# A change to a kernel

A Trainium2 kernel in Tile for eight cores. Each change is traced through the code before it is run; then its result is given, and at the end why.

## The inputs

From the reference program:

~~~python
D_MODEL = 1024
BATCH = 1
SEQ = 1024
DEPTH = 1
CHUNK = 64
MIX_WIDTH = D_MODEL
POOL_WIDTH = MIX_WIDTH // 2
POOL_WINDOWS = (2, 4, 8, 16)
POOL_GROUPS = len(POOL_WINDOWS)
POOL_GROUP_DIM = POOL_WIDTH // POOL_GROUPS
HGRN_WIDTH = MIX_WIDTH - POOL_WIDTH
HGRN_EXPAND = 128
HGRN_HEADS = HGRN_WIDTH // HGRN_EXPAND
HGRN_DK = HGRN_EXPAND
HGRN_DV = HGRN_WIDTH // HGRN_HEADS
IN_COLS = POOL_WIDTH + 4 * HGRN_WIDTH
D_FF = 2816
CONV_WIDTH = 3
LN_EPS = 1e-5
RMS_EPS = 1e-6
ALPHA = (2.0 * DEPTH) ** 0.25
BETA = (8.0 * DEPTH) ** -0.25
kernel_name = "hymba_pool_hgrn2_deepnorm_block"
_first_inputs = setup_float32
_narrow_inputs = setup_float32
~~~

The reference program's inputs, by name, type and shape, before any split over the cores:

~~~text
x: bfloat16 [1, 1024, 1024]
w_in: bfloat16 [1, 1024, 2560]
pool_w: bfloat16 [1, 4, 128, 128]
pool_scale: bfloat16 [1, 512]
hgrn_lb: bfloat16 [2, 512]
hgrn_gnorm: bfloat16 [1, 128]
w_out: bfloat16 [1, 1024, 1024]
ln1_g: bfloat16 [1, 1024]
ln1_b: bfloat16 [1, 1024]
w_up: bfloat16 [1, 1024, 5632]
conv_w: bfloat16 [1, 3, 5632]
conv_b: bfloat16 [1, 5632]
w_down: bfloat16 [1, 2816, 1024]
ln2_g: bfloat16 [1, 1024]
ln2_b: bfloat16 [1, 1024]
~~~

## The kernel

This version passes the check below. Lines that stand in the diff are not repeated here, as marked.

~~~python
import numpy as np
import ml_dtypes
from concourse import mybir
import concourse.bass as bass
from concourse.kernels.custom_comms.mesh import tile_mesh_allgather_device, tile_mesh_alltoall_device
A = mybir.ActivationFunctionType
O = mybir.AluOpType
BF = mybir.dt.bfloat16
F32 = mybir.dt.float32
U16 = mybir.dt.uint16
ds = bass.ds
G8 = [list(range(8))]
ALPHA = 2.0 ** 0.25
WINDOWS = (2, 4, 8, 16)
NLEV = 5
FLOOR = 1.2e-7
def input_shard_spec():
    return {}
def _global_consts():
    t = np.arange(128)
    tau = t[:, None]
    tt = t[None, :]
# ... lines 23 to 30 stand in the diff
        r = s0 + H - 1
        mats.append(np.where(tt > r, span(r, tt), span(tt, r)))
# ... lines 33 to 43 stand in the diff
    for c in range(8):
        h, j = c // 2, c % 2
        w = WINDOWS[h]
        tau, tt = t[:, None], t[None, :]
        band = ((tau <= tt) & (tau > tt - w)).astype(np.float32)
        diag = band / w - np.eye(128)
        first = band / np.minimum(tt + 1, w) - np.eye(128)
        cross = ((tau - 128) > tt - w).astype(np.float32) / w
        halo = np.zeros((128, 128), np.float32)
        halo[:16] = cross[112:]
        out[c, :, 0:128] = first if j == 0 else diag
        out[c, :, 128:256] = diag
        out[c, :, 256:384] = cross
        out[c, :, 384:512] = 0.0 if j == 0 else halo
        out[c, :, 512:640] = halo
    return out.astype(ml_dtypes.bfloat16)
def _flags():
    f = np.zeros((8, 128, 2), np.float32)
    for c in range(8):
        f[c, :, 0] = c % 2
    return f
def kernel(tc, ins, outs):
    nc = tc.nc
    V, S, G, T = nc.vector, nc.scalar, nc.gpsimd, nc.tensor
    D = nc.sync
    pid = nc.partition_id()
    h = nc.snap(pid // 2)
    j = nc.snap(pid % 2)
    x, w_in = ins["x"], ins["w_in"]
    gc_d = nc.inline_tensor(_global_consts(), name="gconst")
    cc_d = nc.inline_tensor(_core_consts(), name="cconst")
    fl_d = nc.inline_tensor(_flags(), name="fconst")
    from contextlib import ExitStack
    with ExitStack() as es:
# ... lines 78 to 110 stand in the diff
        S.dma_start(out=prm[3:4, :], in_=ins["pool_scale"][:, ds(h * 128, 128)])
# ... lines 112 to 153 stand in the diff
            n = 128 if m < 2 else 96
            T.transpose(pp[0:n, 16 + 8 * m:24 + 8 * m], cw[:, 128 * m:128 * m + n], ident[0:8, 0:8])
        prmT = cp.tile([128, 40], F32, name="prmT")
        V.memset(prmT[:], 0.0)
        V.tensor_copy(out=prmT[:, 0:12], in_=pp[:, 0:12])
        V.tensor_copy(out=prmT[:, 16:32], in_=pp[:, 16:32])
        V.tensor_copy(out=prmT[0:96, 32:40], in_=pp[0:96, 32:40])
# ... lines 161 to 288 stand in the diff
            V.tensor_tensor(out=x8k[:], in0=kT[:], in1=E[:, 0, 256:512], op=O.mult)
            lev = [(x8k, x8q)]
            for li, H in enumerate((8, 16, 32, 64)):
                X = wp.tile([128, 256], BF, name=f"X{H}", bufs=1)
                Ev = E[:, 1 + li // 2, 256 * (li % 2):256 * (li % 2) + 256].rearrange("p (n s i) -> p n s i", s=2, i=H)
                Xv = X[:].rearrange("p (n s i) -> p n s i", s=2, i=H)
                V.tensor_tensor(out=Xv[:, :, 0], in0=kT[:].rearrange("p (n s i) -> p n s i", s=2, i=H)[:, :, 0], in1=Ev[:, :, 0], op=O.mult)
                V.tensor_tensor(out=Xv[:, :, 1], in0=q2[:].rearrange("p (n s i) -> p n s i", s=2, i=H)[:, :, 1], in1=Ev[:, :, 1], op=O.mult)
                lev.append((X, X))
            qP = wp.tile([128, 256], BF, name="qP", bufs=1)
            V.tensor_tensor(out=qP[:], in0=q2[:], in1=E[:, 3, 0:256], op=O.mult)
            kS = wp.tile([128, 128], BF, name="kS", bufs=1)
# ... lines 301 to 306 stand in the diff
                pl = ps.tile([128, 2, 128], F32, name="pl", tag="s1", bufs=4)
                a_, b_ = lev[l]
                for b in range(2):
                    T.matmul(pl[:, b], lhsT=a_[:, 128 * b:128 * b + 128], rhs=b_[:, 128 * b:128 * b + 128], start=True, stop=True)
                V.copy_predicated(out=P[:], mask=mask(l), data=pl[:])
            p2 = ps.tile([128, 128], F32, name="p2", tag="s1", bufs=4)
# ... lines 313 to 318 stand in the diff
            T.matmul(pd[:, 1], lhsT=xp[:, 1], rhs=ccst[:, 128:256], start=True, stop=False)
            T.matmul(pd[:, 1], lhsT=xp[:, 0], rhs=ccst[:, 256:384], start=False, stop=True)
            dT = wp.tile([128, 2, 128], BF, name="dT", bufs=1)
            S.copy(out=dT[:], in_=pd[:])
            py = ps.tile([128, 256], F32, name="py", tag="s1", bufs=4)
            T.matmul(py[:], lhsT=pw[:], rhs=dT[:].rearrange("p b t -> p (b t)"), start=True, stop=True)
            ysend = wp.tile([128, 8, 2, 64], BF, name="ysend")
# ... lines 326 to 331 stand in the diff
            sin = wp.tile([128, 128], BF, name="sin")
            dd = wp.tile([128, 1], F32, name="dd")
            if w == 0:
                V.tensor_scalar(out=sin[:], in0=s0, scalar1=flg[:, 0:1], scalar2=None, op0=O.mult)
                V.tensor_tensor(out=dd[:], in0=sv2[:, 1, 128:129], in1=sv2[:, 1, 129:130], op=O.add)
                ss = wp.tile([128, 128], F32, name="ss")
                V.scalar_tensor_tensor(out=ss[:], in0=s0, scalar=dd[:], in1=s1, op0=O.mult, op1=O.add)
                st_state["S"] = ss
            else:
                ss = st_state["S"]
                V.scalar_tensor_tensor(out=dd[:], in0=sv2[:, 0, 128:129], scalar=-1.0, in1=sv2[:, 0, 129:130], op0=O.add, op1=O.add)
                t1 = wp.tile([128, 128], F32, name="t1s", bufs=1)
                V.scalar_tensor_tensor(out=t1[:], in0=ss[:], scalar=dd[:], in1=s0, op0=O.mult, op1=O.add)
                V.scalar_tensor_tensor(out=sin[:], in0=t1[:], scalar=flg[:, 0:1], in1=ss[:], op0=O.mult, op1=O.add)
            po = ps.tile([128, 256], F32, name="po", tag="s1", bufs=4)
            T.matmul(po[:, 0:128], lhsT=v[:, 0], rhs=P[:, 0], start=True, stop=False)
            T.matmul(po[:, 0:128], lhsT=sin[:], rhs=qP[:, 0:128], start=False, stop=True)
            T.matmul(po[:, 128:256], lhsT=v[:, 1], rhs=P[:, 1], start=True, stop=False)
            T.matmul(po[:, 128:256], lhsT=v[:, 0], rhs=P2[:], start=False, stop=False)
            T.matmul(po[:, 128:256], lhsT=sin[:], rhs=qt[:], start=False, stop=True)
            o2 = wp.tile([128, 256], BF, name="o2", bufs=1)
            S.activation(out=o2[:], in_=po[:], func=A.Square)
            pm = ps.tile([128, 256], F32, name="pm", tag="s1", bufs=4)
            T.matmul(pm[:], lhsT=ones_m, rhs=o2[:], start=True, stop=True)
            lr = wp.tile([128, 256], F32, name="lr", bufs=1)
            S.activation(out=lr[:], in_=pm[:], func=A.Ln, scale=1.0 / 128, bias=eps[:, 0:1])
            rs = wp.tile([128, 256], F32, name="rs", bufs=1)
            S.activation(out=rs[:], in_=lr[:], func=A.Exp, scale=-0.5)
            t2 = wp.tile([128, 256], BF, name="t2", bufs=1)
            V.tensor_tensor(out=t2[:], in0=po[:], in1=rs[:], op=O.mult)
# ... lines 362 to 375 stand in the diff
            V.tensor_tensor(out=q[:, 0:2], in0=pr[:, 0], in1=pr[:, 1], op=O.add)
            V.tensor_tensor(out=q[:, 2:3], in0=pr[:, 0, 0:1], in1=pr[:, 1, 0:1], op=O.subtract)
# ... lines 378 to 397 stand in the diff
                T.transpose(pz[:, k], zn[:, 128 * k:128 * k + 128], ident)
            for k in range(4):
                V.tensor_scalar(out=hs[:, k], in0=pz[:, k], scalar1=prmT[:, 4 + k:5 + k], scalar2=prmT[:, 8 + k:9 + k], op0=O.mult, op1=O.add)
            hT = wp.tile([128, 8, 4, 128], BF, name="hT", tag="big8")
            tile_mesh_allgather_device(tc, hT[:].rearrange("p r k t -> p r (k t)"), hs[:].rearrange("p k t -> p (k t)"), "R p f -> S p R f", replica_groups=G8, stream="h")
            hr = wp.tile([128, 512], BF, name="hr", bufs=1)
# ... lines 404 to 418 stand in the diff
                        c_, k = kt // 4, kt % 4
                        rhs = hT[:, :, k, :].rearrange("p (b c) (j i) -> p c j b i", c=2, j=2)[:, c_]
                        T.matmul(pu[:n, :], lhsT=w_up[:, part, kt, 128 * m:128 * m + n], rhs=rhs, start=kt == 0, stop=kt == 7)
                    u = wp.tile([128, 514], BF, name="u", bufs=3)
                    if w == 0:
                        G.memset(u[:n, 0:2], 0.0)
                    else:
                        G.tensor_copy(out=u[:n, 0:2], in_=tails[m, part][:n, :])
                    S.copy(out=u[:n, 2:514], in_=pu[:n, :])
                    if w == 0:
                        tl = cp.tile([128, 2], BF, name=f"tl{m}{part}")
                        G.tensor_copy(out=tl[:n, :], in_=u[:n, 512:514])
                        tails[m, part] = tl
# ... lines 432 to 464 stand in the diff
            V.tensor_tensor(out=ob[:], in0=o1[:], in1=rowB[:, 3], op=O.add)
            oall = wp.tile([128, 8, 512], BF, name="oall", tag="big8")
            tile_mesh_allgather_device(tc, oall[:], ob[:], "R p f -> S p R f", replica_groups=G8, stream="o")
# ... lines 468 to 478 stand in the diff
~~~

## The check

Each version is built for the chip and then run in the instruction-level simulator with its race detector on. The run must end, and the outputs must be finite and agree with the reference within bounds. A version can fail by a data race, a semaphore race, a deadlock, NaN or inf, wrong values, a read of memory that it has not written, or a refusal by the build. The simulator fills memory that was never written with NaN and refuses most reads of bytes that still belong to an earlier tile. Tile gives a tile its slot at its first write; tiles of one tag take their slots in the order in which the code first writes them, while other ready work may be reordered; a deadlock over slots is found when the kernel is built.

## Change 1, to the kernel above

~~~diff
--- before.py
+++ after.py
@@ -23,8 +23,7 @@
     def span(lo, hi):
         return ((tau > lo) & (tau <= hi)).astype(np.float32)
     r8 = (tt // 8) * 8 + 3
-    a8 = span(r8, tt) - span(tt, r8)
-    mats = [a8, -a8]
+    mats = [np.eye(128, dtype=np.float32), span(r8, tt) - span(tt, r8)]
     masks = [((tau // 8 == tt // 8) & (tau <= tt)).astype(np.float32)]
     for H in (8, 16, 32, 64):
         s0 = (tt // (2 * H)) * 2 * H
@@ -33,11 +32,8 @@
         masks.append(((tau >= s0) & (tau <= r) & (tt > r)).astype(np.float32))
     mats.append((tau <= tt).astype(np.float32))
     mats.append((tau > tt).astype(np.float32))
-    mats.append(np.ones((128, 128), np.float32))
-    mats.append(np.eye(128, dtype=np.float32))
-    mats.append((tau > tt).T.astype(np.float32).T)
     return np.concatenate(mats + masks, axis=1).astype(ml_dtypes.bfloat16)
-NMAT = 11
+NMAT = 8
 def _core_consts():
     out = np.zeros((8, 128, 5 * 128), np.float32)
     t = np.arange(128)
@@ -78,33 +74,32 @@
         cp = es.enter_context(tc.sbuf_pool(name="cp", bufs=1))
         wp = es.enter_context(tc.sbuf_pool(name="wp", bufs=2))
         ps = es.enter_context(tc.psum_pool(name="ps", bufs=1))
-        xin, xh = [], []
-        def load_x(w):
-            a = cp.tile([128, 2, 1024], BF, name=f"xin{w}")
-            D.dma_start(out=a[:], in_=x[0, ds(j * 256 + 512 * w, 256), :].rearrange("(b p) d -> p b d", p=128))
-            b = cp.tile([16, 1024], BF, name=f"xh{w}")
-            off = j * 240 if w == 0 else j * 256 + 496
-            D.dma_start(out=b[:], in_=x[0, ds(off, 16), :])
-            xin.append(a)
-            xh.append(b)
-        wi = {}
-        def load_win(nm, base, dst=None):
-            t_ = cp.tile([128, 8, 128], BF, name=f"w_{nm}") if dst is None else dst
-            ap = t_[:] if dst is None else dst
-            D.dma_start(out=ap, in_=w_in[0].rearrange("(k p) n -> p k n", p=128)[:, :, ds(h * 128 + base, 128)])
-            wi[nm] = t_
+        xin = [cp.tile([128, 2, 1024], BF, name=f"xin{w}") for w in range(2)]
+        xh = [cp.tile([16, 1024], BF, name=f"xh{w}") for w in range(2)]
         gcst = cp.tile([128, (NMAT + NLEV) * 128], BF, name="gcst")
+        w_f = cp.tile([128, 8, 128], BF, name="w_f")
+        w_qg = cp.tile([128, 8, 256], BF, name="w_qg")
         w_ix = cp.tile([128, 8, 256], BF, name="w_ix")
-        load_x(0)
-        load_win("f", 1024)
-        D.dma_start(out=gcst[:], in_=gc_d[:, :])
-        load_win("q", 512)
-        load_win("i", 1536, w_ix[:, :, 0:128])
-        load_win("xp", 0, w_ix[:, :, 128:256])
-        load_win("g", 2048)
-        flg = cp.tile([128, 2], F32, name="flg")
         lbB = cp.tile([128, 2, 128], BF, name="lbB")
         prm = cp.tile([12, 128], BF, name="prm")
+        flg = cp.tile([128, 2], F32, name="flg")
+        ccst = cp.tile([128, 5 * 128], BF, name="ccst")
+        pw = cp.tile([128, 128], BF, name="pw")
+        cw = cp.tile([8, 352], BF, name="cw")
+        w_out = cp.tile([128, 8, 512], BF, name="w_outt")
+        xres = cp.tile([128, 2, 512], BF, name="xres")
+        w_up = cp.tile([128, 2, 8, 352], BF, name="w_upt")
+        rowB = cp.tile([128, 4, 512], BF, name="rowB")
+        w_dn = cp.tile([128, 8, 3, 512], BF, name="w_dnt")
+        wiv = w_in[0].rearrange("(k p) n -> p k n", p=128)
+        def load_win(dst, base):
+            D.dma_start(out=dst, in_=wiv[:, :, ds(h * 128 + base, 128)])
+        def load_x(w):
+            off = j * 240 if w == 0 else j * 256 + 496
+            for b in range(2):
+                D.dma_start(out=xin[w][:, b], in_=x[0, ds(j * 256 + 512 * w + 128 * b, 128), :])
+            D.dma_start(out=xh[w][:], in_=x[0, ds(off, 16), :])
+        S.dma_start(out=gcst[:, 0:128], in_=gc_d[:, 0:128])
         S.dma_start(out=lbB[:], in_=ins["hgrn_lb"][:, ds(h * 128, 128)].unsqueeze(0).to_broadcast([128, 2, 128]))
         S.dma_start(out=prm[0:2, :], in_=ins["hgrn_lb"][:, ds(h * 128, 128)])
         S.dma_start(out=prm[2:3, :], in_=ins["hgrn_gnorm"][:, :])
@@ -112,42 +107,54 @@
         S.dma_start(out=prm[4:8, :], in_=ins["ln1_g"][0, ds(j * 512, 512)].rearrange("(k p) -> k p", p=128))
         S.dma_start(out=prm[8:12, :], in_=ins["ln1_b"][0, ds(j * 512, 512)].rearrange("(k p) -> k p", p=128))
         S.dma_start(out=flg[:], in_=fl_d[ds(pid, 1), :, :].rearrange("o p f -> (o p) f"))
-        ccst = cp.tile([128, 5 * 128], BF, name="ccst")
-        S.dma_start(out=ccst[:], in_=cc_d[ds(pid, 1), :, :].rearrange("o p f -> (o p) f"))
-        pw = cp.tile([128, 128], BF, name="pw")
-        S.dma_start(out=pw[:], in_=ins["pool_w"][0, ds(h, 1), :, :].rearrange("o p f -> (o p) f"))
-        cw = cp.tile([8, 352], BF, name="cw")
+        load_x(0)
+        load_win(w_f[:], 1024)
+        load_win(w_qg[:, :, 0:128], 512)
+        D.dma_start(out=gcst[:, 128:], in_=gc_d[:, 128:])
+        load_win(w_ix[:, :, 0:128], 1536)
+        load_win(w_qg[:, :, 128:256], 2048)
+        load_win(w_ix[:, :, 128:256], 0)
+        D.dma_start(out=ccst[:], in_=cc_d[ds(pid, 1), :, :].rearrange("o p f -> (o p) f"))
+        D.dma_start(out=pw[:], in_=ins["pool_w"][0, ds(h, 1), :, :].rearrange("o p f -> (o p) f"))
+        load_x(1)
         for part in range(2):
-            S.dma_start(out=cw[4 * part:4 * part + 3, :], in_=ins["conv_w"][0, :, ds(pid * 352 + 2816 * part, 352)])
-            S.dma_start(out=cw[4 * part + 3:4 * part + 4, :], in_=ins["conv_b"][:, ds(pid * 352 + 2816 * part, 352)])
-        load_x(1)
-        w_out = cp.tile([128, 8, 512], BF, name="w_outt")
-        D.dma_start(out=w_out[:], in_=ins["w_out"][0].rearrange("(k p) n -> p k n", p=128)[:, :, ds(j * 512, 512)])
-        xres = cp.tile([128, 2, 512], BF, name="xres")
+            D.dma_start(out=cw[4 * part:4 * part + 3, :], in_=ins["conv_w"][0, :, ds(pid * 352 + 2816 * part, 352)])
+            D.dma_start(out=cw[4 * part + 3:4 * part + 4, :], in_=ins["conv_b"][:, ds(pid * 352 + 2816 * part, 352)])
+        bulk = []
+        def bulk_load(out, in_, lag=2):
+            i_ = D.dma_start(out=out, in_=in_)
+            if len(bulk) >= lag:
+                tc.add_manual_dep(i_.ins, bulk[-lag].ins.name, mybir.DependencyInfo(mybir.DependencyClass.Sync, mybir.DependencyReason.DATA), reason="pace bulk loads")
+            bulk.append(i_)
+        wov = ins["w_out"][0].rearrange("(k p) n -> p k n", p=128)
+        for k in range(0, 8, 4):
+            bulk_load(w_out[:, k:k + 4], wov[:, k:k + 4, ds(j * 512, 512)])
         for w in range(2):
             for jj in range(2):
-                D.dma_start(out=xres[64 * jj:64 * jj + 64, w, :], in_=x[0, ds(h * 64 + 512 * w + 256 * jj, 64), ds(j * 512, 512)])
-        w_up = cp.tile([128, 2, 8, 352], BF, name="w_upt")
-        for part in range(2):
-            D.dma_start(out=w_up[:, part], in_=ins["w_up"][0].rearrange("(k p) n -> p k n", p=128)[:, :, ds(pid * 352 + 2816 * part, 352)])
-        rowB = cp.tile([128, 4, 512], BF, name="rowB")
+                bulk_load(xres[64 * jj:64 * jj + 64, w, :], x[0, ds(h * 64 + 512 * w + 256 * jj, 64), ds(j * 512, 512)])
+        wuv = ins["w_up"][0].rearrange("(k p) n -> p k n", p=128)
+        for k in range(0, 8, 4):
+            for part in range(2):
+                bulk_load(w_up[:, part, k:k + 4], wuv[:, k:k + 4, ds(pid * 352 + 2816 * part, 352)])
         for k, nm in enumerate(("ln1_g", "ln1_b", "ln2_g", "ln2_b")):
-            D.dma_start(out=rowB[:, k, :], in_=ins[nm][:, ds(j * 512, 512)].to_broadcast([128, 512]))
-        w_dn = cp.tile([128, 8, 3, 512], BF, name="w_dnt")
+            bulk_load(rowB[:, k, :], ins[nm][:, ds(j * 512, 512)].to_broadcast([128, 512]))
         wdv = ins["w_down"][0].rearrange("(r f) n -> f r n", f=352)
-        for m in range(3):
-            n = 128 if m < 2 else 96
-            D.dma_start(out=w_dn[:n, :, m, :], in_=wdv[128 * m:128 * m + n, :, ds(j * 512, 512)])
+        for r in range(0, 8, 4):
+            for m in range(3):
+                n = 128 if m < 2 else 96
+                bulk_load(w_dn[:n, r:r + 4, m, :], wdv[128 * m:128 * m + n, r:r + 4, ds(j * 512, 512)])
         def mat(k, n=1):
             return gcst[:, k * 128:(k + n) * 128]
-        ident = mat(9)
-        ones_m = mat(8)
+        ident = mat(0)
+        ones_t = cp.tile([128, 128], BF, name="ones_t")
+        V.memset(ones_t[:], 1.0)
+        ones_m = ones_t[:]
         def mask(l):
             return gcst[:, (NMAT + l) * 128:(NMAT + l + 1) * 128].bitcast(U16).unsqueeze(1).to_broadcast([128, 2, 128])
         eps = cp.tile([128, 3], F32, name="eps")
         V.memset(eps[:, 0:1], 1e-6)
         V.memset(eps[:, 1:2], 1e-5)
-        S.preload_act_table_set("gelu_apprx_tanh_and_others")
+        S.preload_act_table_set("natural_log_exp_and_others")
         pp = ps.tile([128, 64], BF, name="pp", tag="m", bufs=1)
         T.transpose(pp[:, 0:12], prm[:, :], ident[0:12, 0:12])
         for m in range(3):
@@ -161,128 +168,145 @@
         def cvp(m, part, k):
             n = 128 if m < 2 else 96
             return prmT[0:n, 16 + 8 * m + 4 * part + k:16 + 8 * m + 4 * part + k + 1]
-        a2 = cp.tile([128, 4], F32, name="a2")
-        V.tensor_tensor(out=a2[:, 0:1], in0=prmT[:, 0:1], in1=prmT[:, 1:2], op=O.subtract)
-        S.activation(out=a2[:, 1:2], in_=a2[:, 0:1], func=A.Tanh, scale=0.5)
-        V.tensor_scalar(out=a2[:, 2:3], in0=a2[:, 1:2], scalar1=-0.25, scalar2=0.25, op0=O.mult, op1=O.add)
-        V.tensor_scalar(out=a2[:, 3:4], in0=a2[:, 1:2], scalar1=0.25, scalar2=-0.25, op0=O.mult, op1=O.add)
-        a2B = cp.tile([128, 4, 128], F32, name="a2B")
-        V.tensor_tensor(out=a2B[:, 0], in0=lbB[:, 0], in1=lbB[:, 1], op=O.subtract)
-        S.activation(out=a2B[:, 1], in_=a2B[:, 0], func=A.Tanh, scale=0.5)
-        V.tensor_scalar(out=a2B[:, 2], in0=a2B[:, 1], scalar1=-0.25, scalar2=0.25, op0=O.mult, op1=O.add)
-        V.tensor_scalar(out=a2B[:, 3], in0=a2B[:, 1], scalar1=0.25, scalar2=0.75 + FLOOR, op0=O.mult, op1=O.add)
-        gn = cp.tile([128, 1], F32, name="gn")
-        V.tensor_scalar(out=gn[:], in0=prmT[:, 2:3], scalar1=0.5, scalar2=None, op0=O.mult)
+        lq = cp.tile([128, 6], F32, name="lq")
+        V.tensor_tensor(out=lq[:, 0:1], in0=prmT[:, 0:1], in1=prmT[:, 1:2], op=O.subtract)
+        V.tensor_scalar(out=lq[:, 1:2], in0=lq[:, 0:1], scalar1=40.0, scalar2=None, op0=O.min)
+        S.activation(out=lq[:, 2:3], in_=lq[:, 1:2], func=A.Exp)
+        S.activation(out=lq[:, 3:4], in_=lq[:, 2:3], func=A.Ln, bias=1.0)
+        V.tensor_scalar(out=lq[:, 4:5], in0=lq[:, 3:4], scalar1=-1.0, scalar2=None, op0=O.mult)
+        l1mlb = lq[:, 4:5]
+        lr_ = cp.tile([128, 4, 128], F32, name="lrow")
+        lbr = cp.tile([128, 2, 128], F32, name="lbr")
+        V.tensor_tensor(out=lr_[:, 0], in0=lbB[:, 1], in1=lbB[:, 0], op=O.subtract)
+        V.tensor_scalar(out=lr_[:, 1], in0=lr_[:, 0], scalar1=40.0, scalar2=None, op0=O.min)
+        S.activation(out=lr_[:, 2], in_=lr_[:, 1], func=A.Exp)
+        S.activation(out=lr_[:, 3], in_=lr_[:, 2], func=A.Ln, bias=1.0)
+        S.activation(out=lbr[:, 0], in_=lr_[:, 3], func=A.Exp, scale=-1.0)
+        lw_ = cp.tile([128, 3, 128], F32, name="lw_")
+        V.tensor_scalar(out=lw_[:, 0], in0=lr_[:, 0], scalar1=-1.0, scalar2=40.0, op0=O.mult, op1=O.min)
+        S.activation(out=lw_[:, 1], in_=lw_[:, 0], func=A.Exp)
+        S.activation(out=lw_[:, 2], in_=lw_[:, 1], func=A.Ln, bias=1.0)
+        S.activation(out=lbr[:, 1], in_=lw_[:, 2], func=A.Exp, scale=-1.0)
+        lbRow, omlRow = lbr[:, 0], lbr[:, 1]
         def bc2(ap):
             return ap.unsqueeze(1).to_broadcast([128, 2, 128])
         st_state = {}
-        def stage1(w):
+        def stage1(w, res):
             xT = wp.tile([128, 8, 272], BF, name="xT")
+            pts = []
             for b in range(2):
                 pt = ps.tile([128, 8, 128], BF, name="pt", tag="s1", bufs=4)
                 for k in range(8):
                     T.transpose(pt[:, k, :], xin[w][:, b, 128 * k:128 * k + 128], ident)
                 V.tensor_copy(out=xT[:, 0:4, 16 + 128 * b:144 + 128 * b], in_=pt[:, 0:4])
                 S.copy(out=xT[:, 4:8, 16 + 128 * b:144 + 128 * b], in_=pt[:, 4:8])
+            pf = ps.tile([128, 2, 128], F32, name="pf", tag="s1", bufs=4)
+            for b in range(2):
+                for k in range(8):
+                    T.matmul(pf[:, b], lhsT=xT[:, k, 16 + 128 * b:144 + 128 * b], rhs=w_f[:, k], start=k == 0, stop=k == 7)
+            fc = wp.tile([128, 2, 128], F32, name="fc", bufs=1)
+            V.tensor_scalar(out=fc[:], in0=pf[:], scalar1=-40.0, scalar2=None, op0=O.max)
+            e1 = wp.tile([128, 2, 128], F32, name="e1", bufs=1)
+            S.activation(out=e1[:], in_=fc[:], func=A.Exp, scale=-1.0)
+            L1 = wp.tile([128, 2, 128], F32, name="L1", bufs=1)
+            S.activation(out=L1[:], in_=e1[:], func=A.Ln, bias=1.0)
+            le = wp.tile([128, 2, 128], F32, name="le", bufs=1)
+            V.tensor_tensor(out=le[:], in0=e1[:], in1=bc2(lbRow), op=O.mult)
+            L2 = le
+            S.activation(out=L2[:], in_=le[:], func=A.Ln, bias=1.0)
+            sn = wp.tile([128, 2, 128], F32, name="sn", bufs=1)
+            G.tensor_tensor(out=sn[:], in0=fc[:], in1=L1[:], op=O.add)
+            lh = wp.tile([128, 2, 128], BF, name="lh", bufs=1)
+            V.tensor_tensor(out=lh[:], in0=L2[:], in1=L1[:], op=O.subtract)
+            yield
+            pfT = ps.tile([128, 256], F32, name="pfT", tag="s1", bufs=4)
+            for k in range(8):
+                T.matmul(pfT[:], lhsT=w_f[:, k], rhs=xT[:, k, 16:272], start=k == 0, stop=k == 7)
+            fcT = wp.tile([128, 256], F32, name="fcT", bufs=1)
+            V.tensor_scalar(out=fcT[:], in0=pfT[:], scalar1=-40.0, scalar2=None, op0=O.max)
+            pqg = ps.tile([128, 2, 256], F32, name="pqg", tag="s1", bufs=4)
+            for z in range(2):
+                for k in range(8):
+                    T.matmul(pqg[:, z], lhsT=w_qg[:, k, 128 * z:128 * z + 128], rhs=xT[:, k, 16:272], start=k == 0, stop=k == 7)
+            eT = wp.tile([128, 256], F32, name="eT", bufs=1)
+            S.activation(out=eT[:], in_=fcT[:], func=A.Exp, scale=-1.0)
+            LT = eT
+            S.activation(out=LT[:], in_=eT[:], func=A.Ln, bias=1.0)
+            sT = wp.tile([128, 256], F32, name="sT", bufs=1)
+            G.tensor_tensor(out=sT[:], in0=fcT[:], in1=LT[:], op=O.add)
+            kT = wp.tile([128, 256], BF, name="kT", bufs=1)
+            S.activation(out=kT[:], in_=sT[:], func=A.Exp, scale=-1.0, bias=l1mlb)
+            qc = wp.tile([128, 512], F32, name="qc", bufs=1)
+            V.tensor_scalar(out=qc[:], in0=pqg[:].rearrange("p z t -> p (z t)"), scalar1=-40.0, scalar2=None, op0=O.max)
+            S.activation(out=qc[:], in_=qc[:], func=A.Exp, scale=-1.0)
+            S.activation(out=qc[:], in_=qc[:], func=A.Ln, bias=1.0)
+            S.activation(out=qc[:], in_=qc[:], func=A.Exp, scale=-1.0)
+            qs = qc[:].rearrange("p (z t) -> p z t", z=2)
+            q2 = wp.tile([128, 256], BF, name="q2", bufs=1)
+            V.tensor_tensor(out=q2[:], in0=pqg[:, 0], in1=qs[:, 0], op=O.mult)
+            gate = wp.tile([128, 256], BF, name="gate")
+            V.scalar_tensor_tensor(out=gate[:], in0=pqg[:, 1], scalar=prmT[:, 2:3], in1=qs[:, 1], op0=O.mult, op1=O.mult)
+            yield
             pth = ps.tile([128, 8, 16], BF, name="pth", tag="s1", bufs=4)
             for k in range(8):
                 T.transpose(pth[:, k, :], xh[w][:, 128 * k:128 * k + 128], ident[0:16, 0:16])
             V.tensor_copy(out=xT[:, :, 0:16], in_=pth[:])
-            pf = ps.tile([128, 2, 128], F32, name="pf", tag="s1", bufs=4)
-            for b in range(2):
-                for k in range(8):
-                    T.matmul(pf[:, b], lhsT=xT[:, k, 16 + 128 * b:144 + 128 * b], rhs=wi["f"][:, k], start=k == 0, stop=k == 7)
-            tf = wp.tile([128, 2, 128], F32, name="tf", bufs=1)
-            S.activation(out=tf[:], in_=pf[:], func=A.Tanh, scale=0.5)
-            def projT(nm):
-                p = ps.tile([128, 256], F32, name="pT", tag="s1", bufs=4)
-                for k in range(8):
-                    T.matmul(p[:], lhsT=wi[nm][:, k], rhs=xT[:, k, 16:272], start=k == 0, stop=k == 7)
-                return p
-            pfT = projT("f")
-            tfT = wp.tile([128, 256], F32, name="tfT", bufs=1)
-            S.activation(out=tfT[:], in_=pfT[:], func=A.Tanh, scale=0.5)
-            kT = wp.tile([128, 256], BF, name="kT", bufs=1)
-            V.tensor_scalar(out=kT[:], in0=tfT[:], scalar1=a2[:, 3:4], scalar2=a2[:, 2:3], op0=O.mult, op1=O.add)
-            mf = wp.tile([128, 2, 128], F32, name="mf", bufs=1)
-            V.tensor_tensor(out=mf[:], in0=tf[:], in1=bc2(a2B[:, 2]), op=O.mult)
-            fg = wp.tile([128, 2, 128], F32, name="fg", bufs=1)
-            V.tensor_tensor(out=fg[:], in0=mf[:], in1=bc2(a2B[:, 3]), op=O.add)
-            kn = wp.tile([128, 2, 128], F32, name="kn", bufs=1)
-            G.tensor_tensor(out=kn[:], in0=bc2(a2B[:, 2]), in1=mf[:], op=O.subtract)
-            pqT = projT("q")
-            tq = wp.tile([128, 256], F32, name="tq", bufs=1)
-            S.activation(out=tq[:], in_=pqT[:], func=A.Tanh, scale=0.5)
-            q2 = wp.tile([128, 256], BF, name="q2", bufs=1)
-            V.scalar_tensor_tensor(out=q2[:], in0=tq[:], scalar=1.0, in1=pqT[:], op0=O.add, op1=O.mult)
-            pgT = projT("g")
-            tg = wp.tile([128, 256], F32, name="tg", bufs=1)
-            S.activation(out=tg[:], in_=pgT[:], func=A.Tanh, scale=0.5)
-            gg = wp.tile([128, 256], F32, name="gg", bufs=1)
-            V.scalar_tensor_tensor(out=gg[:], in0=tg[:], scalar=1.0, in1=pgT[:], op0=O.add, op1=O.mult)
-            gate = wp.tile([128, 256], BF, name="gate")
-            G.tensor_scalar(out=gate[:], in0=gg[:], scalar1=gn[:], scalar2=None, op0=O.mult)
             pix = ps.tile([128, 2, 256], F32, name="pix", tag="s1", bufs=4)
-            for b in range(2):
-                for k in range(8):
-                    T.matmul(pix[:, b], lhsT=xT[:, k, 16 + 128 * b:144 + 128 * b], rhs=w_ix[:, k], start=k == 0, stop=k == 7)
-            v = wp.tile([128, 2, 128], BF, name="v", bufs=1)
-            S.activation(out=v[:], in_=pix[:, :, 0:128], func=A.Copy, scale=0.5)
-            xp = wp.tile([128, 2, 128], BF, name="xp", bufs=1)
-            S.copy(out=xp[:], in_=pix[:, :, 128:256])
+            for z in range(2):
+                for b in range(2):
+                    for k in range(8):
+                        T.matmul(pix[:, z, 128 * b:128 * b + 128], lhsT=xT[:, k, 16 + 128 * b:144 + 128 * b], rhs=w_ix[:, k, 128 * z:128 * z + 128], start=k == 0, stop=k == 7)
+            vx = wp.tile([128, 4, 128], BF, name="vx", bufs=1)
+            V.tensor_copy(out=vx[:].rearrange("p a b -> p (a b)"), in_=pix[:].rearrange("p a b -> p (a b)"))
+            v, xp = vx[:, 0:2], vx[:, 2:4]
             pxh = ps.tile([16, 128], F32, name="pxh", tag="s1", bufs=4)
             for k in range(8):
                 T.matmul(pxh[:], lhsT=xT[:, k, 0:16], rhs=w_ix[:, k, 128:256], start=k == 0, stop=k == 7)
             xph = wp.tile([16, 128], BF, name="xph")
-            S.copy(out=xph[:], in_=pxh[:])
-            lf = wp.tile([128, 2, 128], F32, name="lf", bufs=1)
-            S.preload_act_table_set("natural_log_exp_and_others")
-            S.activation(out=lf[:], in_=fg[:], func=A.Ln)
-            lh = wp.tile([128, 2, 128], BF, name="lh", bufs=1)
-            V.tensor_copy(out=lh[:], in_=lf[:])
-            ll = wp.tile([128, 2, 128], BF, name="ll", bufs=1)
-            V.tensor_tensor(out=ll[:], in0=lf[:], in1=lh[:], op=O.subtract)
-            E = wp.tile([128, 4, 512], BF, name="E", bufs=1)
-            for bank in range(4):
-                pe = ps.tile([128, 2, 2, 128], F32, name="pe", tag="s1", bufs=4)
-                if bank < 3:
-                    for b in range(2):
-                        for z, l in enumerate((lh, ll)):
-                            T.matmul(pe[:, :, b, :], lhsT=l[:, b], rhs=mat(2 * bank, 2).rearrange("p (l t) -> p l t", l=2), start=z == 0, stop=z == 1)
-                else:
-                    for b in range(2):
-                        for z, l in enumerate((lh, ll)):
-                            T.matmul(pe[:, 0, b, :], lhsT=l[:, b], rhs=mat(6), start=z == 0, stop=z == 1)
-                    for z, l in enumerate((lh, ll)):
-                        T.matmul(pe[:, 1, 0, :], lhsT=l[:, 0], rhs=mat(7), start=z == 0, stop=z == 1)
-                    for z, l in enumerate((lh, ll)):
-                        T.matmul(pe[:, 1, 1, :], lhsT=l[:, 1], rhs=mat(6), start=z == 0, stop=False)
-                    for z, l in enumerate((lh, ll)):
-                        T.matmul(pe[:, 1, 1, :], lhsT=l[:, 0], rhs=ones_m, start=False, stop=z == 1)
-                S.activation(out=E[:, bank], in_=pe[:].rearrange("p l b t -> p (l b t)"), func=A.Exp)
-                if bank == 3:
-                    snd = wp.tile([128, 130], BF, name="snd")
-                    dt_ = wp.tile([128, 1], F32, name="dt_")
-                    S.activation(out=dt_[:], in_=pe[:, 1, 1, 127:128], func=A.Exp)
-                    V.tensor_copy(out=snd[:, 128:129], in_=dt_[:])
-                    V.tensor_tensor(out=snd[:, 129:130], in0=dt_[:], in1=snd[:, 128:129], op=O.subtract)
+            V.tensor_copy(out=xph[:], in_=pxh[:])
             pn = ps.tile([128, 2, 128], F32, name="pn", tag="s1", bufs=4)
-            for z, l in enumerate((lh, ll)):
-                T.matmul(pn[:, 0], lhsT=mat(10), rhs=l[:, 0], start=z == 0, stop=False)
-            for z, l in enumerate((lh, ll)):
-                T.matmul(pn[:, 0], lhsT=ones_m, rhs=l[:, 1], start=False, stop=z == 1)
-            for z, l in enumerate((lh, ll)):
-                T.matmul(pn[:, 1], lhsT=mat(10), rhs=l[:, 1], start=z == 0, stop=z == 1)
-            en = wp.tile([128, 2, 128], F32, name="en", bufs=1)
-            S.activation(out=en[:], in_=pn[:], func=A.Exp)
+            T.matmul(pn[:, 0], lhsT=mat(7), rhs=lh[:, 0], start=True, stop=False)
+            T.matmul(pn[:, 0], lhsT=ones_m, rhs=lh[:, 1], start=False, stop=True)
+            T.matmul(pn[:, 1], lhsT=mat(7), rhs=lh[:, 1], start=True, stop=True)
+            pd1 = ps.tile([128, 2], F32, name="pd1", tag="s1", bufs=4)
+            T.matmul(pd1[:, 0:1], lhsT=lh[:, 0], rhs=ones_t[:, 0:1], start=True, stop=False)
+            T.matmul(pd1[:, 0:1], lhsT=lh[:, 1], rhs=ones_t[:, 0:1], start=False, stop=True)
+            dn = wp.tile([128, 2, 128], F32, name="dn", bufs=1)
+            V.tensor_tensor(out=dn[:], in0=pn[:], in1=sn[:], op=O.subtract)
+            en = dn
+            S.activation(out=en[:], in_=dn[:], func=A.Exp)
             kh = wp.tile([128, 2, 128], BF, name="kh", bufs=1)
-            V.tensor_tensor(out=kh[:], in0=kn[:], in1=en[:], op=O.mult)
+            V.tensor_tensor(out=kh[:], in0=en[:], in1=bc2(omlRow), op=O.mult)
+            snd = wp.tile([128, 130], BF, name="snd")
+            dt_ = wp.tile([128, 1], F32, name="dt_")
+            S.activation(out=dt_[:], in_=pd1[:, 0:1], func=A.Exp)
+            V.tensor_copy(out=snd[:, 128:129], in_=dt_[:])
+            V.tensor_tensor(out=snd[:, 129:130], in0=dt_[:], in1=snd[:, 128:129], op=O.subtract)
             pS = ps.tile([128, 128], F32, name="pS", tag="s1", bufs=4)
             for b in range(2):
                 T.matmul(pS[:], lhsT=kh[:, b], rhs=v[:, b], start=b == 0, stop=b == 1)
             V.tensor_copy(out=snd[:, 0:128], in_=pS[:])
             srv = wp.tile([128, 8, 130], BF, name="srv")
             tile_mesh_allgather_device(tc, srv[:], snd[:], "R p f -> S p R f", replica_groups=G8, stream="st")
+            yield
+            E = wp.tile([128, 4, 512], BF, name="E", bufs=1)
+            pe = ps.tile([128, 2, 128], F32, name="pe", tag="s1", bufs=4)
+            for b in range(2):
+                T.matmul(pe[:, b, :], lhsT=lh[:, b], rhs=mat(1), start=True, stop=True)
+            S.activation(out=E[:, 0, 0:256], in_=pe[:].rearrange("p b t -> p (b t)"), func=A.Exp)
+            S.activation(out=E[:, 0, 256:512], in_=pe[:].rearrange("p b t -> p (b t)"), func=A.Exp, scale=-1.0)
+            for bank in range(1, 4):
+                pe = ps.tile([128, 2, 2, 128], F32, name="pe", tag="s1", bufs=4)
+                if bank < 3:
+                    for b in range(2):
+                        T.matmul(pe[:, :, b, :], lhsT=lh[:, b], rhs=mat(2 * bank, 2).rearrange("p (l t) -> p l t", l=2), start=True, stop=True)
+                else:
+                    for b in range(2):
+                        T.matmul(pe[:, 0, b, :], lhsT=lh[:, b], rhs=mat(6), start=True, stop=True)
+                    T.matmul(pe[:, 1, 0, :], lhsT=lh[:, 0], rhs=mat(7), start=True, stop=True)
+                    T.matmul(pe[:, 1, 1, :], lhsT=lh[:, 1], rhs=mat(6), start=True, stop=False)
+                    T.matmul(pe[:, 1, 1, :], lhsT=lh[:, 0], rhs=ones_m, start=False, stop=True)
+                S.activation(out=E[:, bank], in_=pe[:].rearrange("p l b t -> p (l b t)"), func=A.Exp)
             x8q = wp.tile([128, 256], BF, name="x8q", bufs=1)
             V.tensor_tensor(out=x8q[:], in0=q2[:], in1=E[:, 0, 0:256], op=O.mult)
             x8k = wp.tile([128, 256], BF, name="x8k", bufs=1)
@@ -301,6 +325,7 @@
             V.tensor_tensor(out=kS[:], in0=kT[:, 0:128], in1=E[:, 3, 256:384], op=O.mult)
             qt = wp.tile([128, 128], BF, name="qt", bufs=1)
             V.tensor_tensor(out=qt[:], in0=q2[:, 128:256], in1=E[:, 3, 384:512], op=O.mult)
+            yield
             P = wp.tile([128, 2, 128], BF, name="P")
             G.memset(P[:], 0.0)
             for l in range(NLEV):
@@ -313,6 +338,7 @@
             T.matmul(p2[:], lhsT=kS[:], rhs=qP[:, 128:256], start=True, stop=True)
             P2 = wp.tile([128, 128], BF, name="P2", bufs=1)
             S.copy(out=P2[:], in_=p2[:])
+            yield
             pd = ps.tile([128, 2, 128], F32, name="pd", tag="s1", bufs=4)
             T.matmul(pd[:, 0], lhsT=xp[:, 0], rhs=ccst[:, 0:128] if w == 0 else ccst[:, 128:256], start=True, stop=False)
             T.matmul(pd[:, 0], lhsT=xph[:], rhs=ccst[0:16, 384:512] if w == 0 else ccst[0:16, 512:640], start=False, stop=True)
@@ -326,6 +352,7 @@
             def dup(ap):
                 return ap.rearrange("p (b i) -> p b i", b=4).unsqueeze(2).to_broadcast([128, 4, 2, 64])
             V.tensor_scalar(out=ysend[:, :, 0, :].rearrange("p (b c) i -> p b c i", c=2), in0=dup(py[:]), scalar1=prmT[:, 3:4], scalar2=None, op0=O.mult)
+            yield
             sv2 = wp.tile([128, 2, 130], BF, name="sv2")
             V.tensor_copy(out=sv2[:], in_=srv[:, ds(2 * h, 2), :])
             s0, s1 = sv2[:, 0, 0:128], sv2[:, 1, 0:128]
@@ -362,14 +389,16 @@
             V.tensor_tensor(out=ysend[:, :, 1, :].rearrange("p (b c) i -> p b c i", c=2), in0=dup(t2[:]), in1=dup(gate[:]), op=O.mult)
             yrv = wp.tile([128, 2, 8, 64], BF, name="yrv")
             tile_mesh_alltoall_device(tc, yrv[:], ysend[:], "R p S a i -> S p a R i", replica_groups=G8, stream="y")
-            return yrv
-        def norm(z, nm):
+            res["y", w] = yrv
+            yield
+        def norm(z, nm, res):
             bs = wp.tile([128, 6], F32, name=f"bs{nm}")
             V.bn_stats(out=bs[:], in_=z[:])
             sv = wp.tile([128, 2], F32, name=f"sv{nm}")
             V.bn_aggr(out=sv[:], in_=bs[:])
             sr = wp.tile([128, 8, 2], F32, name=f"sr{nm}")
             tile_mesh_allgather_device(tc, sr[:], sv[:], "R p f -> S p R f", replica_groups=G8, stream="n")
+            yield
             pr = wp.tile([128, 2, 2], F32, name=f"pr{nm}")
             V.tensor_copy(out=pr[:], in_=sr[:, ds(2 * h, 2), :])
             q = wp.tile([128, 8], F32, name=f"nq{nm}")
@@ -378,20 +407,22 @@
             V.tensor_tensor(out=q[:, 3:4], in0=q[:, 2:3], in1=q[:, 2:3], op=O.mult)
             V.scalar_tensor_tensor(out=q[:, 4:5], in0=q[:, 3:4], scalar=0.5, in1=q[:, 1:2], op0=O.mult, op1=O.add)
             V.tensor_scalar(out=q[:, 5:6], in0=q[:, 0:1], scalar1=0.5, scalar2=None, op0=O.mult)
-            S.preload_act_table_set("natural_log_exp_and_others")
             S.activation(out=q[:, 6:7], in_=q[:, 4:5], func=A.Ln, scale=0.5, bias=eps[:, 1:2])
             S.activation(out=q[:, 7:8], in_=q[:, 6:7], func=A.Exp, scale=-0.5)
             zn = wp.tile([128, 512], BF, name=f"zn{nm}")
             V.tensor_scalar(out=zn[:], in0=z[:], scalar1=q[:, 5:6], scalar2=q[:, 7:8], op0=O.subtract, op1=O.mult)
-            return zn
-        def stage2(w, yrv):
+            res[0] = zn
+        def stage2(w, res):
+            yrv = res["y", w]
             px = ps.tile([128, 512], F32, name="px", tag="m", bufs=1)
             for a in range(2):
                 for hh in range(4):
                     T.matmul(px[:], lhsT=yrv[:, a, 2 * hh:2 * hh + 2, :].rearrange("p r i -> p (r i)"), rhs=w_out[:, 4 * a + hh, :], start=a + hh == 0, stop=a * 4 + hh == 7)
-            z = wp.tile([128, 512], F32, name="z")
+            z = wp.tile([128, 512], F32, name="z", bufs=1)
             V.scalar_tensor_tensor(out=z[:], in0=xres[:, w, :], scalar=ALPHA, in1=px[:], op0=O.mult, op1=O.add)
-            zn = norm(z, "1")
+            r_ = {}
+            yield from norm(z, "1", r_)
+            zn = r_[0]
             hs = wp.tile([128, 4, 128], BF, name="hs")
             pz = ps.tile([128, 4, 128], BF, name="pz", tag="m", bufs=1)
             for k in range(4):
@@ -404,15 +435,18 @@
             G.tensor_tensor(out=hr[:], in0=zn[:], in1=rowB[:, 0], op=O.mult)
             hr2 = wp.tile([128, 512], F32, name="hr2")
             G.tensor_tensor(out=hr2[:], in0=hr[:], in1=rowB[:, 1], op=O.add)
-            return hT, hr2
+            res["h", w] = hT
+            res["r", w] = hr2
+            yield
         tails = {}
-        def stage3(w, hT):
+        def stage3(w, res):
+            hT = res["h", w]
             asend = wp.tile([128, 8, 3, 128], BF, name="asend", bufs=1)
             if True:
                 G.memset(asend[96:128, :, 2, :], 0.0)
+            accs = {}
             for m in range(3):
                 n = 128 if m < 2 else 96
-                acc = []
                 for part in range(2):
                     pu = ps.tile([128, 512], F32, name="pu", tag="u", bufs=3)
                     for kt in range(8):
@@ -432,33 +466,41 @@
                     m2 = wp.tile([128, 512], BF, name="m2")
                     S.activation(out=m2[:n, :], in_=pu[:n, :], func=A.Identity, scale=cvp(m, part, 2), bias=cvp(m, part, 3))
                     m0 = wp.tile([128, 512], BF, name="m0")
-                    G.tensor_scalar(out=m0[:n, :], in0=u[:n, 0:512], scalar1=cvp(m, part, 0), scalar2=None, op0=O.mult)
+                    (G if part == 1 else V).tensor_scalar(out=m0[:n, :], in0=u[:n, 0:512], scalar1=cvp(m, part, 0), scalar2=None, op0=O.mult)
                     m1 = wp.tile([128, 512], BF, name="m1")
                     V.tensor_scalar(out=m1[:n, :], in0=u[:n, 1:513], scalar1=cvp(m, part, 1), scalar2=None, op0=O.mult)
                     s_ = wp.tile([128, 512], BF, name="s_")
                     V.tensor_tensor(out=s_[:n, :], in0=m2[:n, :], in1=m1[:n, :], op=O.add)
-                    ac = wp.tile([128, 512], BF, name=f"ac{part}")
+                    ac = wp.tile([128, 512], BF, name=f"ac{part}", bufs=3)
                     V.tensor_tensor(out=ac[:n, :], in0=s_[:n, :], in1=m0[:n, :], op=O.add)
-                    acc.append(ac)
+                    accs[m, part] = ac
+                    yield
+            for m in range(3):
+                n = 128 if m < 2 else 96
                 ga = wp.tile([128, 512], BF, name="ga")
-                S.activation(out=ga[:n, :], in_=acc[0][:n, :], func=A.Gelu_apprx_tanh)
+                S.activation(out=ga[:n, :], in_=accs[m, 0][:n, :], func=A.Gelu_apprx_tanh)
                 for jj in range(2):
                     o_ = asend[:n, :, m, 64 * jj:64 * jj + 64].rearrange("p (b c) i -> p b c i", c=2)
                     def dp(t_):
                         return t_[:n, 256 * jj:256 * jj + 256].rearrange("p (b i) -> p b i", b=4).unsqueeze(2).to_broadcast([n, 4, 2, 64])
-                    V.tensor_tensor(out=o_, in0=dp(ga), in1=dp(acc[1]), op=O.mult)
+                    V.tensor_tensor(out=o_, in0=dp(ga), in1=dp(accs[m, 1]), op=O.mult)
+                yield
             arv = wp.tile([128, 8, 3, 128], BF, name="arv")
             tile_mesh_alltoall_device(tc, arv[:].rearrange("p r m t -> p r (m t)"), asend[:].rearrange("p r m t -> p r (m t)"), replica_groups=G8, stream="a")
-            return arv
-        def stage4(w, arv, hr2):
+            res["a", w] = arv
+            yield
+        def stage4(w, res):
+            arv, hr2 = res["a", w], res["r", w]
             pz2 = ps.tile([128, 512], F32, name="pz2", tag="m", bufs=1)
             for R in range(8):
                 for m in range(3):
                     n = 128 if m < 2 else 96
                     T.matmul(pz2[:], lhsT=arv[:n, R, m, :], rhs=w_dn[:n, R, m, :], start=R + m == 0, stop=R == 7 and m == 2)
-            z2 = wp.tile([128, 512], F32, name="z2")
+            z2 = wp.tile([128, 512], F32, name="z2", bufs=1)
             V.scalar_tensor_tensor(out=z2[:], in0=hr2[:], scalar=ALPHA, in1=pz2[:], op0=O.mult, op1=O.add)
-            zn2 = norm(z2, "2")
+            r_ = {}
+            yield from norm(z2, "2", r_)
+            zn2 = r_[0]
             o1 = wp.tile([128, 512], BF, name="o1", bufs=1)
             V.tensor_tensor(out=o1[:], in0=zn2[:], in1=rowB[:, 2], op=O.mult)
             ob = wp.tile([128, 512], BF, name="ob")
@@ -468,11 +510,34 @@
             for jj in range(2):
                 dst = outs[0][0, 512 * w + 256 * jj:512 * w + 256 * jj + 256, :].rearrange("(b i) (c n) -> i b c n", b=4, c=2)
                 D.dma_start(out=dst, in_=oall[64 * jj:64 * jj + 64].rearrange("p (b c) n -> p b c n", c=2))
-        y0 = stage1(0)
-        y1 = stage1(1)
-        h0, r0 = stage2(0, y0)
-        h1, r1 = stage2(1, y1)
-        a0 = stage3(0, h0)
-        a1 = stage3(1, h1)
-        stage4(0, a0, r0)
-        stage4(1, a1, r1)
+            yield
+        res = {}
+        gens = {}
+        stages = {1: stage1, 2: stage2, 3: stage3, 4: stage4}
+        def adv(st, w, n=1):
+            if (st, w) not in gens:
+                gens[st, w] = stages[st](w, res)
+            for _ in range(n):
+                next(gens[st, w], None)
+        E_ = mybir.EngineType
+        with tc.manual_schedule(engines={E_.PE, E_.Activation, E_.DVE}):
+            adv(1, 0, 4)
+            adv(1, 1, 1)
+            adv(1, 0, 2)
+            adv(1, 1, 1)
+            adv(1, 0, 9)
+            adv(1, 1, 2)
+            adv(2, 0, 1)
+            adv(1, 1, 2)
+            adv(2, 0, 9)
+            adv(1, 1, 9)
+            adv(3, 0, 1)
+            adv(2, 1, 1)
+            adv(3, 0, 2)
+            adv(2, 1, 9)
+            adv(3, 0, 9)
+            adv(3, 1, 9)
+            adv(4, 0, 1)
+            adv(3, 1, 9)
+            adv(4, 0, 9)
+            adv(4, 1, 9)
~~~

### Trace

1. The diff in order.
- Constants: eye moves to matrix 0, one a8 at 1, the duplicates go, and NMAT becomes 8.
- Loads: tiles are declared up front, q and g weights share `w_qg`, `gcst` loads in two pieces, and bulk loads are cut and paced by `add_manual_dep`.
- `ident = mat(0)`, and ones move to `ones_t`.
- Bounds: tanh becomes exp/ln, through `lq`, `lr_`, `lbr`, `lw_`.
- stage1: a generator with a new gate chain, only `lh` (no `ll`), `pqg`, `pix` laid out (z, b), new `vx` and `pd1`, and E after the state send.
- norm and stages 2 to 4: generators. `z` and `z2` drop to bufs=1, `ac` gets bufs=3, and half of `m0` moves to V.
- Driver: `manual_schedule` over PE, Activation and DVE, with `adv` calls.

2. Constant indices. The matrices are eye 0, a8 1, four levels 2-5, `tau <= tt` 6 and `tau > tt` 7: eight. The masks are 1+4 = NLEV, so gcst is 13·128 wide. Banks 1 and 2 read `mat(2, 2)` and `mat(4, 2)`, the levels. Old `mat(10)` was `(tau > tt)` transposed twice, equal to matrix 7. `mask(l)` starts at NMAT. Columns 0:128 come from S and 128: from D, covering every column.

3. Loads. w_qg receives 0:128 from base 512 (q) and 128:256 from 2048 (g); w_ix gets i and xp. xin gets 128 rows for each b. w_out and w_up each cover k=0..7, and w_dn covers r=0..7 for the `:n` rows read. Can the pacing form a cycle? `bulk[-lag]` is always an earlier load; the chain is i to i-2, acyclic in either direction, and the destinations are disjoint. Nothing closes a loop.

4. Gate algebra. Is the same f computed? lb = sigmoid(p0-p1). `lr_` 0 is lb1-lb0, so exp(-ln(1+e^that)) = lb in `lbr[:, 0]`; `lbr[:, 1]` is 1-lb by the negated argument. f = lb+(1-lb)/(1+e) = (1+lb·e)/(1+e) with e = e^-x, hence `lh` = L2-L1. Column form: `l1mlb` = -ln(1+e^(p0-p1)) = ln(1-lb), and kT = exp(-(x+LT)+l1mlb) = (1-lb)(1-sigmoid). The old kT, (0.25-0.25t')(1-t), is the same product.

5. Factors of two. Old q2 was (1+tanh)·q = 2 silu, paired with v at `scale=0.5`; new q2 is q·sigmoid and vx is unscaled. The old gate took gn = 0.5·gnorm times 2 silu; the new one takes `prmT[:, 2:3]` times silu. The state kh·v doubles and qP halves. These agree.

6. Extremes. fc is at least -40, so e1 is at most e^40, about 2.4e17, and L1 about 40: finite. For large x, e is 0 and L1 is 0, giving k = exp(-x). Could `exp(-a8)` overflow? The spans reach at most four steps and f is bounded below by lb, so each log is at least ln(lb); at lb = 0.5 that is about -0.7 a step. Removing FLOOR matters only for an extremely small lb, which the printed setups do not show.

7. Precision without `ll`. Rounding each log to bf16 gives a relative error up to about 2^-8. Sums that are small in magnitude have a tiny absolute error, and large negative sums are multiplied by a vanishing exponential. Intermediates around this were already bf16. No large discrepancy follows.

8. State send. `pd1[:, 0:1]` sums lh of both blocks against a ones column, giving [dk,1], the total that old `pe[:, 1, 1, 127:128]` held. kh = exp(pn-sn)·(1-lb), equal to the old kn·en. The unwritten `pd1` column 1 is not read. vx index z·2+b matches pix's (z, 128b) layout, so `vx[:, 0:2]` is v.

9. PSUM. The Trainium skill's PSUM page says a first_mm clears bits over the whole bank, not data. pqg completes z=0 before z=1; pix completes each (z, b) before the next; pn and pe also close each group in sequence. No open group is interrupted. pqg is 2·256·4 = 2048 bytes, one bank. Banks: m 1, s1 4, u 3 = 8.

10. Operands. `dn`, `q2` and `gate` have one PSUM tensor and one SBUF tensor each. G's `sn`, `sT` and part-1 `m0` read SBUF only. The in-place activations (`le`, `eT`, `qc`, `dn`) have equal input and output access patterns. Exp and Ln share the preloaded set; Gelu sits in another, and the old code also reached Gelu after the log preload in norm without a preload of its own. The skill's ScalarE page says the back end places a load before every activation that needs one.

11. SBUF, in bytes per partition, each tile padded to 32. cp: xin 8192, xh 4096, gcst 3328, w_f/w_qg/w_ix 10240, lbB 512, prm 256, flg 32, ccst 1280, pw 256, cw 704, w_out 8192, xres 2048, w_up 11264, rowB 4096, w_dn 24576, ones/eps/prmT/lq 480, lr_ 2048, lbr 1024, lw_ 1536, tl 192: 84352.
wp: xT to kh 24576; snd, dt_, srv 4800; E and X tiles 7168; qP, kS, qt 1024; P, P2, dT 1792; ysend to t1 7296; o2 to t2 3072; yrv 4096; norm smalls 768; zn 4096; z and z2 4096; hs 2048; big8 16384; hr and hr2 5120; asend 6144; u 3168; m0/m1/m2/s_ 8192; ac 6144; ga 2048; arv 12288; o1 and ob 3072: 127392.
The total is 211744 against about 212,800, leaving about 1,100. The passing version: cp 2016 less, wp 1536 more, so 211264. Growth is 480; only an unseen reserve between about 1,100 and about 1,600 would refuse it.

12. Slots under the driver. stage1 segments are A (lh), B (gate), C (send), D (E), E (P), F (pool), G (finish). The calls run w0 A-D, w1 A, w0 E-F, w1 B, w0 G, w1 C-D. Could a bufs=1 tile be rewritten before its reader is issued? lh(w1) in A follows w0 D, its last reader. kT and q2(w1) in B follow w0 D. vx, qP and qt(w1) follow w0 G, which reads `v[:, 0]`, `qP` and `qt`. gate has two slots. Closed.

13. Later stages. After w1 D: stage2(0) to its norm yield, w1 E-F, rest of stage2(0), w1 G, stage3(0) first part. `res["y", 0]` was set in w0 G, `res["h", 0]` before stage3(0), and `res["y", 1]` before stage2(1). z(0)'s last read, `zn`, is in `adv(2, 0, 9)`, before z(1). px and pz on tag m are each consumed inside their segment.

14. stage3 has 6+3+1 = 10 yields. For w0: 1+2+9 = 12, finished. For w1: 9, then after `adv(4, 0, 1)` nine more, which issue the alltoall. ac has three slots per part for three m; w0's Gelu reads precede w1's writes. stage4(0) ends before stage4(1), so z2 is safe. big8 order is hT0, hT1, oall0, oall1, with hT0 read out before oall0.

15. Collectives. Per-stream order stays w0 then w1, and for "n" norm1 twice then norm2 twice. Interleaving between streams changes, identically on all cores. The internals are not printed; nothing visible reuses a buffer early.

16. Weighing. No wrong index or formula was met, and code order is a feasible slot order. The riskiest new access is w1's rewrite of `vx` and `qP` in an interleaved schedule; it closes because `adv(1, 0, 9)` precedes `adv(1, 1, 2)`. The remaining risks are the about 1,100 free bytes and unseen collective behaviour. A pass is forecast.

Verdict before the run: it passes the check (chance of passing: 77 in 100).

### Result

The version passed the check.

## Why change 1 passed

A near version deadlocked:

~~~text
concourse.bass_interp.DeadlockException: Deadlock detected!
Tile z2_1325 (needed by I-1326, InstTensorScalarPtr from kernel.py::500) is waiting for a slot of tag 'z2' (without tag= or offset=, a tile's tag is its name) of pool 'wp' (bufs=1); all of that tag's slots are held by z2_1280.
If the tiles on a line above must be live at the same time, raise bufs= for their tag or give some of them another tag.
Core 0, ins I-1328, InstBNStats from kernel.py::396 deadlocked waiting for instruction I-1326, InstTensorScalarPtr from kernel.py::500 to complete in instruction I-1328
[cut]
~~~

From that version to this one:

~~~diff
--- before.py
+++ after.py
@@ -540,5 +540,4 @@
             adv(4, 0, 1)
             adv(3, 1, 9)
-            adv(4, 1, 1)
             adv(4, 0, 9)
             adv(4, 1, 9)
~~~

The tightest place is the single `z2` slot. The change cut `z2` to `bufs=1` and split stage4 at the yield inside `norm`. The tile is written and read by `bn_stats` before that yield, but its last read, `V.tensor_scalar(out=zn[:], in0=z[:], ...)`, comes after it.

Under `manual_schedule` DVE keeps the order in which the `adv` calls issue its work. Here `adv(4, 0, 1)`, then `adv(4, 0, 9)`, and only then `adv(4, 1, 9)`, put w0's last read ahead of w1's write.

The near version had `adv(4, 1, 1)` before `adv(4, 0, 9)`. On DVE the write of w1's `z2` then stood ahead of w0's `zn`, which had to run to free the slot. The message reports the slot wait: `z2_1325`, needed by I-1326, waits while `z2_1280` holds the tag's only slot, and I-1328, the `InstBNStats`, waits for I-1326. `stage4` makes one `z2` per call, and `adv(4, 0, 1)` comes first, so the held `z2_1280` is w0's and the waiting `z2_1325` is w1's.

The rule, from the message and the code: under `manual_schedule`, when both run on one listed engine, a second tile of a `bufs=1` tag must be written after the first tile's last reader in engine order. The sibling `z` keeps it through `adv(2, 0, 9)` before `adv(2, 1, 1)`, which writes w1's `z`.

The trace in hindsight. The forecast was right. Step 14 decided it: "stage4(0) ends before stage4(1), so z2 is safe" names the order whose loss deadlocked the near version. Step 16 put `vx` and `qP` first instead, though step 12 had closed them correctly.

Recounted, the segments and yields, the eight banks, 84352 + 127392 = 211744 bytes, about 1,100 left and growth of 480 all hold.

Step 15 rested on unseen collective internals, and step 11 left open an unseen reserve; the pass settles both for the build and the simulator. Step 7's loss of `ll` was argued, not bounded, and the pass settles it for the check's inputs. A chip run was not run.

To carry over. When a change splits stages into interleaved generators under a manual engine order and cuts a tile to one buffer, find that tile's last read after each yield and check that the driver issues it before the next tile of the tag is written.
